# A change to a kernel

A Trainium2 kernel in Tile. Each change is traced through the code before it is run; then its result is given, and at the end why.

## The inputs

From the reference program:

~~~python
D_MODEL = 2048
BATCH = 1
SEQ = 256
DEPTH = 2
DEC_BATCH = 8
DEC_SEQ = 8
PAST_LEN = 2048
PAGE_SIZE = 128
N_MIXERS = 2
N_CONV_LAYERS = (DEPTH + 1) // 2
N_ATTN_LAYERS = DEPTH // 2
CONV_WIDTH = 31
CONV_STATE = CONV_WIDTH - 1
WINDOWS = (128, 512, 2048)
DILATIONS = (1, 4, 16)
N_GROUPS = 3
HEAD_DIM = 128
HEADS_PER_GROUP = D_MODEL // (2 * HEAD_DIM)
GROUP_WIDTH = HEADS_PER_GROUP * HEAD_DIM
QKV_WIDTH = N_GROUPS * 3 * GROUP_WIDTH
D_FF = 4 * D_MODEL
RMS_EPS = 1e-6
LN_EPS = 1e-5
NEG_INF = -1e30
SCALE = HEAD_DIM ** -0.5
kernel_name = "conformer_conv_dilated_swa_hybrid_step"
_first_inputs = setup_inputs
_narrow_inputs = setup_inputs
~~~

The reference program's inputs, by name, type and shape:

~~~text
x_prompt: float32 [1, 256, 2048]
x_sample: float32 [8, 8, 2048]
state_conv: float32 [1, 8, 30, 2048]
cache_kv_w128: float32 [1, 8, 128, 2, 8, 128]
cache_kv_w512: float32 [1, 8, 512, 2, 8, 128]
cache_kv_w2048: float32 [1, 8, 2048, 2, 8, 128]
norm_mix: float32 [2, 2048]
norm_mlp: float32 [2, 2048]
norm_final: float32 [2048]
conv_w_pw1: float32 [1, 2048, 4096]
conv_b_pw1: float32 [1, 4096]
conv_w_dw: float32 [1, 31, 2048]
conv_b_dw: float32 [1, 2048]
conv_ln_g: float32 [1, 2048]
conv_ln_b: float32 [1, 2048]
conv_w_pw2: float32 [1, 2048, 2048]
conv_b_pw2: float32 [1, 2048]
attn_w_qkv: float32 [1, 2048, 9216]
attn_w_o: float32 [1, 1024, 2048]
mlp_w1: float32 [2, 2048, 8192]
mlp_w2: float32 [2, 8192, 2048]
~~~

## The kernel

This version passes the check below. Parts that the changes do not touch are left out, as marked.

~~~python
from contextlib import ExitStack
import concourse.bass as bass
import concourse.tile as tile
from concourse import mybir
from concourse._compat import with_exitstack
import concourse._compat as _compat
def _warn_once_fixed(msg, *args, **kwargs):
    kwargs.pop("level", None)
    pass
_compat.warn_once_per_call_stack = _warn_once_fixed
_compat.log.warn_once_per_call_stack = _warn_once_fixed
try:
# ... lines 13 to 16 left out
F32 = mybir.dt.float32
# ... lines 18 to 20 left out
OP = mybir.AluOpType
AX = mybir.AxisListType
D = 2048
KB = D // 128
SEQ = 256
NB = 8
NS = 8
T = SEQ + NB * NS
H = 8
G = 3
CW = 31
HALO = CW - 1
SEG = HALO + 8
NSEG = T // 8
RMS_EPS = 1e-6
LN_EPS = 1e-5
NEG = -1e30
# ... lines 38 to 44 stand in the diff
V_MIX = (0, 16)
V_MLP = (32, 48)
V_FIN = 64
V_BPW1 = 80
V_BDW = 112
V_LNG = 128
V_LNB = 144
V_BPW2 = 160
V_N = 176
C_ID = 0
C_I2 = 128
C_SEL = 192
C_MN = 200
# ... lines 58 to 64 stand in the diff
def decoder_step(ctx: ExitStack, tc: tile.TileContext, I, O):
    nc = tc.nc
    pe, act, dve, pool, sp = nc.tensor, nc.scalar, nc.vector, nc.gpsimd, nc.sync
    consts = ctx.enter_context(tc.tile_pool(name="consts", bufs=1))
    rings = ctx.enter_context(tc.tile_pool(name="rings", bufs=3))
    small = ctx.enter_context(tc.tile_pool(name="small", bufs=2))
    big = ctx.enter_context(tc.tile_pool(name="big", bufs=1))
    tmps = [tc.tile_pool(name="tmp", bufs=2)]
    tmp = tmps[0].__enter__()
    psum = ctx.enter_context(tc.tile_pool(name="psum", bufs=3, space=bass.MemoryType.PSUM))
    x = consts.tile([128, KB, T], F32, name="x")
    vecs = consts.tile([128, V_N], F32, name="vecs")
    act.dma_start(vecs[:, :V_BPW1], I["vecs"][:, :V_BPW1])
    ones = consts.tile([128, 128], F32, name="ones")
    pool.memset(ones, 1.0)
    cst = consts.tile([128, C_N], F32, name="cst")
    ident = cst[:, C_ID:C_ID + 128]
# ... lines 82 to 85 left out
    def mm_tile():
        return psum.tile([128, 512], F32, name="mm", bufs=3)
    def s_tile():
        return psum.tile([128, 512], F32, name="s", bufs=3)
    def o_tile():
        return psum.tile([128, 1024], F32, name="o", bufs=1)
    def load(src, units=16):
        raw = rings.tile([128, 2048], F32, name="raw", bufs=4)
        sp.dma_start(raw[:, :units * 128], src)
        return raw
    def split(raw, u0, units):
        n = units * 128
        wh = rings.tile([128, 1024], F32R, name="wh", bufs=4)
        wl = rings.tile([128, 1024], F32R, name="wl", bufs=4)
        r = raw[:, u0 * 128:u0 * 128 + n]
        act.activation(wh[:, :n], r, AF.Copy)
        dve.tensor_sub(wl[:, :n], r, wh[:, :n])
        return wh, wl
    class Chunk:
        def __init__(self, src, units=16):
            self.raw, self.units, self.parts = load(src, units), units, {}
        def part(self, p):
# ... lines 108 to 110 left out
        def __getitem__(self, u):
            wh, wl = self.part(u // 8)
# ... lines 113 to 116 left out
        pe.matmul(ps, wh, xh, start=start, stop=False)
        pe.matmul(ps, wh, xl, start=False, stop=False)
        pe.matmul(ps, wl, xh, start=False, stop=stop)
    def split_in(hi, lo, src, scale=None):
        if scale is None:
            act.activation(hi, src, AF.Copy)
            dve.tensor_sub(lo, src, hi)
        else:
            act.activation(hi, src, AF.Copy, scale=scale)
            dve.scalar_tensor_tensor(lo, src, scale, hi, op0=OP.mult, op1=OP.subtract)
    tiny = consts.tile([128, 2], F32, name="tiny")
    def rsqrt(out, v, after=None, temps=None):
        if after is not None:
            act.activation(tiny[:, 0:1], after, AF.Sqrt)
        s, y = temps or (tmp.tile([128, T], F32, name="q", bufs=2) for _ in range(2))
        act.activation(s, v, AF.Sqrt)
        if after is not None:
# ... lines 134 to 136 left out
        dve.scalar_tensor_tensor(s, s, -0.5, v, op0=OP.mult, op1=OP.mult)
        dve.scalar_tensor_tensor(out, s, 1.5, y, op0=OP.add, op1=OP.mult)
    def tokens(acc, n, eps):
        ps = s_tile()
        rs = small.tile([128, 4, 4], F32, name="rs", bufs=1)
        v, y, u, w = (rs[:, i, :3] for i in range(4))
        dve.memset(rs, 1.0)
        for i in range(3):
            m = min(128, T - 128 * i)
            pe.matmul(ps[:m, i:i + 1], acc[:, 128 * i:128 * i + m], ones[:, :1], start=True, stop=True)
        dve.tensor_scalar(rs[:, 0, :2], ps[:, :2], 1.0 / n, eps, op0=OP.mult, op1=OP.add)
        dve.tensor_scalar(rs[:64, 0, 2:3], ps[:64, 2:3], 1.0 / n, eps, op0=OP.mult, op1=OP.add)
# ... lines 149 to 151 left out
        dve.scalar_tensor_tensor(w, u, -0.5, v, op0=OP.mult, op1=OP.mult)
        dve.scalar_tensor_tensor(u, w, 1.5, y, op0=OP.add, op1=OP.mult)
        dg = tmp.tile([128, T], F32, name="q", bufs=2)
        for i in range(3):
            m = min(128, T - 128 * i)
            dve.tensor_scalar(dg[:m, 128 * i:128 * i + m], ident[:m, :m], u[:m, i:i + 1], None, op0=OP.mult)
        pr = s_tile()
        for i in range(3):
            m = min(128, T - 128 * i)
            pe.matmul(pr[:, 128 * i:128 * i + m], ones[:m], dg[:m, 128 * i:128 * i + m], start=True, stop=True)
        return pr[:, :T]
    class Norm:
        def __init__(self, gain):
            self.gain = gain
            self.acc = small.tile([128, T], F32, name="acc", bufs=1)
            self.n = 0
        def add(self, kb, sq=None, eng=dve):
            if self.n == 0:
                act.activation(self.acc, x[:, kb], AF.Square)
            else:
                if sq is None:
                    sq = tmp.tile([128, T], F32, name="sq", bufs=2)
                act.activation(sq, x[:, kb], AF.Square)
                eng.tensor_add(self.acc, self.acc, sq)
            self.n += 1
# ... lines 177 to 194 left out
    if True:
# ... lines 196 to 198 left out
        al = big.tile([128, KB, T], F32R, name="al")
# ... lines 200 to 218 left out
        with tc.tile_pool(name="conv", bufs=1) as conv:
# ... lines 220 to 226 left out
                    sts[q] = conv.tile([128, 4, NB * HALO], F32, name="st", bufs=2)
# ... lines 228 to 242 left out
            def glu_steps(f):
                box = {}
                def half(j, k):
                    def go():
                        if f == 0:
                            if k == 0:
                                box[j] = conv.tile([128, T], F32, name="pacc", bufs=4)
                                dve.tensor_mul(box[j], ps0[j], r0)
                            return
                        if f == 1 and k == 0:
                            box["w"] = w1[j]
                            box[j] = mm_tile()[:, :T]
                        elif k == 0:
                            box["w"] = Chunk(I["pw1"][2 * f + j])
                            box[j] = mm_tile()[:, :T]
                        for kt in range(8 * k, 8 * k + 8):
                            mm3(box[j], box["w"][kt], ah[:, kt], al[:, kt], kt == 0, kt == KB - 1)
# ... lines 260 to 285 left out
            def tap_steps(fs):
# ... lines 287 to 313 left out
                def tap(k):
                    def go():
                        n = max(0, n_pe - PE_FIRST)
                        pool_taps(k)
                        pe_taps(PE_FIRST + n * k // n_dve, PE_FIRST + n * (k + 1) // n_dve)
                        for f in fs:
                            a = seg(box[f][:, :T])
                            if k:
                                dve.scalar_tensor_tensor(a, win(f, k), dw(f, k), a, op0=OP.mult, op1=OP.add)
                            elif f < 2:
                                dve.tensor_scalar(a, win(f, k), dw(f, k), None, op0=OP.mult)
                            else:
                                dve.scalar_tensor_tensor(a, win(f, k), dw(f, k), seg(negm), op0=OP.mult, op1=OP.add)
                    return go
                def end():
                    for f in fs:
# ... lines 330 to 332 left out
                        if f == 0:
                            ps = s_tile()
                            pe.matmul(ps[:, :T], ones, d[:, 0], start=True, stop=True)
                            act.activation(negm, ps[:, :T], AF.Copy, scale=-1.0 / 128)
                        if f < 2:
                            dve.tensor_add(d[:, f], d[:, f], negm)
                        sq = tmp.tile([128, T], F32, name="sq", bufs=2)
                        act.activation(sq, d[:, f], AF.Square)
                        pe.matmul(stats[:, :T], ones, d[:, f], start=(f == 0), stop=(f == KB - 1))
                        pe.matmul(stats[:, 512:512 + T], ones, sq, start=(f == 0), stop=(f == KB - 1))
# ... lines 343 to 345 left out
            for fs in units + [None]:
                main = [g for f in fs for g in glu_steps(f)] if fs else []
                weave(main, prev)
                prev = (tap_steps(fs) if fs[0] < KB - 2 else tap_steps(fs[:1]) + tap_steps(fs[1:])) if fs else []
        e1 = small.tile([128, T], F32, name="acc", bufs=1)
        v = tmp.tile([128, T], F32, name="sg", bufs=2)
        t = tmp.tile([128, T], F32, name="sq", bufs=2)
        act.activation(e1, stats[:, :T], AF.Copy, scale=1.0 / D)
        dve.tensor_scalar(v, stats[:, 512:512 + T], 1.0 / D, LN_EPS, op0=OP.mult, op1=OP.add)
        dve.tensor_mul(t, e1, e1)
        dve.tensor_sub(v, v, t)
        rstd = small.tile([128, T], F32, name="r", bufs=1)
        rsqrt(rstd, v, gates[-1][:, :1])
        dve.tensor_mul(e1, e1, rstd)
        tb = big.tile([128, KB, T], F32, name="bl")
        ps4 = [mm_tile()[:, :T] for _ in range(3)] + [s_tile()[:, :T]]
        def pw2a(q):
            if q < 0:
                return
            w = Chunk(I["pw2a"][q])
            for j in range(4):
                kt = 4 * q + j
                for ob in range(4):
                    mm3(ps4[ob], w[4 * j + ob], ah[:, kt], al[:, kt], kt == 0, kt == KB - 1)
        for kb in range(KB):
# ... lines 371 to 373 left out
            sg = tmp.tile([128, T], F32, name=("sg", "q", "sq")[kb % 3], bufs=2)
# ... lines 375 to 379 left out
            split_in(ah[:, kb], al[:, kb], t)
        bh = big.tile([128, KB, T], F32R, name="bh")
        bl = big.tile([128, KB, T], F32R, name="bl")
        norm = Norm(V_MLP[0])
        def pw2_out(ob, ps):
            dve.scalar_tensor_tensor(x[:, ob], ps, vec(V_BPW2 + ob), x[:, ob], op0=OP.add, op1=OP.add)
            norm.split(ob, bh, bl)
            norm.add(ob)
        pw2a(3)
        for ob in range(4):
            pw2_out(ob, ps4[ob])
        for ob in range(4, KB):
            w = Chunk(I["pw2b"][ob - 4])
            ps = mm_tile()[:, :T]
            for kt in range(KB):
                mm3(ps, w[kt], ah[:, kt], al[:, kt], kt == 0, kt == KB - 1)
            pw2_out(ob, ps)
    def product(src, hi, lo):
        w = Chunk(src)
        ps = mm_tile()[:, :T]
# ... lines 400 to 402 left out
    def four(src, ps4, hi, lo, norm):
        for q in range(4):
            w = Chunk(src[q])
            for j in range(4):
# ... lines 407 to 409 left out
                for ob in range(4):
                    mm3(ps4[ob], w[4 * j + ob], hi[:, kt], lo[:, kt], kt == 0, kt == KB - 1)
    def mlp(layer, norm, done):
        hh = big.tile([128, KB, T], F32R, name="ah")
        hl = big.tile([128, KB, T], F32R, name="al")
        for hc in range(4):
            ps4 = []
            for ob in range(KB):
                if layer == 1 and hc == 0 and ob < 4:
                    if ob == 0:
                        ps4 = [t_()[:, :T] for t_ in (mm_tile, mm_tile, s_tile, s_tile)]
                        four(I["w1a_1"], ps4, bh, bl, norm)
                    ps = ps4[ob]
                else:
                    ps = product(I[f"w1_{layer}"][hc * KB + ob], bh, bl)
                if hc == 0 and ob == 0 and layer == 0:
                    norm.finish()
                t = tmp.tile([128, T], F32, name="sg", bufs=2)
                q = tmp.tile([128, T], F32, name="q", bufs=2)
                dve.scalar_tensor_tensor(t, ps, 0.0, norm.r, op0=OP.max, op1=OP.mult)
                act.activation(q, t, AF.Square)
                split_in(hh[:, ob], hl[:, ob], q)
            for ob in range(KB):
                ps = product(I[f"w2_{layer}"][hc, ob], hh, hl)
                dve.tensor_add(x[:, ob], x[:, ob], ps)
                if hc == 3:
                    done(ob)
    nxt = Norm(V_MIX[1])
    def done0(ob):
        nxt.split(ob, bh, bl)
        nxt.add(ob)
    mlp(0, norm, done0)
    norm = nxt
    tmps[0].__exit__(None, None, None)
    tmp = None
# ... lines 445 to 455 stand in the diff
        B = {}
        def diag(g, c):
            z = zz[:, g * 1024 + c:g * 1024 + c + 1]
            return bass.AP(tensor=z.tensor, offset=z.offset, ap=[list(z.ap[0]), [136, 8], [1, 8]])
        class Stream:
            AHEAD = 3
            def __init__(self):
                self.todo, self.later = [], []
            def add(self, pe_, post=None, chunk=None, part=0):
                self.todo.append((pe_, post, chunk, part))
            def run(self):
                halves = []
                for _, _, c, p in self.todo:
                    if c is not None and (c, p) not in halves:
                        halves.append((c, p))
                order = []
                for c, _ in halves:
                    if c not in order:
                        order.append(c)
                nload = nsplit = 0
                def loads(upto):
                    nonlocal nload
                    while nload < min(upto, len(order)):
                        order[nload].load()
                        nload += 1
                for pe_, post, c, p in self.todo:
                    need = halves.index((c, p)) if c is not None else nsplit - 1 - self.AHEAD
                    while nsplit < min(need + 1 + self.AHEAD, len(halves)):
                        k, q = halves[nsplit]
                        loads(order.index(k) + 1)
# ... lines 486 to 493 stand in the diff
                for f in self.later:
                    f()
        class Late:
            def __init__(self, src, units=16):
                self.src, self.units, self.parts, self.raw = src, units, {}, None
                self.parts_n = -(-units // 8)
            def load(self):
                self.raw = load(self.src, self.units)
            def part(self, p):
                if p not in self.parts:
                    self.parts[p] = split(self.raw, 8 * p, min(8, self.units - 8 * p))
                return self.parts[p]
            def __getitem__(self, u):
                wh, wl = self.part(u // 8)
                c = (u % 8) * 128
                return wh[:, c:c + 128], wl[:, c:c + 128]
        def softmax_tail(S, m, rows):
            l = small.tile([128, 1], F32, name="l")
# ... lines 512 to 523 stand in the diff
                    v = B[h, 2, g]
                    E["vt", g] = ps = s_tile()
                    for kb in range(2):
                        pe.transpose(ps[:, kb * 128:kb * 128 + 128], v[:, kb * 128:kb * 128 + 128], ident)
                    pe.transpose(ps[:64, 256:384], v[:, SEQ:], ident)
                def post():
# ... lines 530 to 542 stand in the diff
                        pe.matmul(ps[:64, g * 64:g * 64 + 64], B[h, 0, g][:, SEQ:], B[h, 1, g][:, SEQ:], start=True,
                                  stop=True)
                def post():
                    E["S"] = S = ap.tile([64, NKEY + NNEW], F32, name="S")
# ... lines 547 to 554 stand in the diff
                def go():
                    if i == 1:
                        both = o_tile()
                    for gs in gss:
                        E["ps", i, gs] = ps = s_tile() if i == 0 else both[:, 512 * (gs[0] // 2):512 * (gs[0] // 2) + 512]
                        for a, g in enumerate(gs):
                            pe.matmul(ps[:, a * n:a * n + n], B[h, 0, g][:, i * 128:i * 128 + 128], B[h, 1, g][:, :n],
                                      start=True, stop=True)
                def post():
                    if i == 0:
                        sp_ = ap.tile([128, 1536], F32, name="Sp")
                        E["Sp"], E["ptp"] = sp_[:, :768], sp_[:, 768:].rearrange("p (a b) -> p a b", b=128)
                    S = E["Sp"]
                    done = 0
                    for gs in gss:
                        w = len(gs) * n
                        dve.tensor_add(S[:, done:done + w], E["ps", i, gs][:, :w], cb[:, off + done:off + done + w])
                        done += w
# ... lines 573 to 588 stand in the diff
                    for c in range(3 * n):
                        g, kb = divmod(c, n)
                        pe.matmul(ps[:, :128], E["vn"][:, g, kb], E["ptp"][:, c], start=(c == 0), stop=(c == 3 * n - 1))
# ... lines 592 to 604 stand in the diff
                    done = last and (k == 2 or p == 1)
                    def go():
                        if first and p == 0:
                            E["qk"] = ps = s_tile()
                            pe.matmul(ps[:, :n], idb, cb[:, B_MS + c0:B_MS + c0 + n], start=True, stop=False)
                        ps = E["qk"]
                        wh, wl = c.part(p)
                        for j in range(nb):
                            pe.matmul(ps[:, :n], qpad[:, g, b0 + j], wh[:, j * n:j * n + n], start=False, stop=False)
                            pe.matmul(ps[:, :n], qpad[:, g, b0 + j], wl[:, j * n:j * n + n], start=False,
                                      stop=(done and j == nb - 1))
                        if done:
                            E["out", k] = ps
                    def post():
                        ps, S = E["out", k], E["S"]
# ... lines 620 to 638 stand in the diff
                        c = (t0 + t) * 128
                        pe.transpose(ps[:, t * 64:t * 64 + 64], E["S"][:, c:c + 128], ident[:64, :64])
                def post():
# ... lines 642 to 649 stand in the diff
                        c = NKEY + g * 64
                        pe.transpose(ps[:64, g * 64:g * 64 + 64], E["S"][:, c:c + 64], ident[:64, :64])
# ... lines 652 to 661 stand in the diff
                        E["o"] = o_tile()
# ... lines 663 to 677 stand in the diff
                    for g in range(G):
# ... lines 679 to 723 stand in the diff
                c = Late(I["qkv"][h, j])
                box = {}
                def quarter(q, c=c, j=j, box=box):
                    def go():
                        if q == 0:
                            box["ps"] = mm_tile()[:, :T]
# ... lines 730 to 746 stand in the diff
                    quarter(q)
            return L
        def wo_steps():
            L = []
            for j in range(8):
                c = Late(I["woa"][j], 2 * HA)
                for a in range(2):
                    for q in range(2):
                        def go(j=j, a=a, c=c, q=q):
                            if q == 0:
                                B["wo", j, a] = mm_tile()[:, :T]
                            for k in range(4 * q, min(4 * q + 4, HA)):
                                mm3(B["wo", j, a], c[a * HA + k], oh[:, k], ol[:, k], k == 0, k == HA - 1)
                        def post(j=j, a=a):
                            ob = 2 * j + a
# ... lines 762 to 784 stand in the diff
            ps = mm_tile()[:, :T]
# ... lines 786 to 792 stand in the diff
    fin = []
    def done1(ob):
        if ob == 0:
            fin.append(big.tile([128, KB, T], F32, name="bh"))
        xg = fin[0]
        nxt.add(ob)
        act.activation(xg[:, ob], x[:, ob], AF.Copy, scale=vec(V_FIN + ob))
# ... lines 800 to 802 left out
    r1 = small.tile([128, T], F32, name="r", bufs=1)
    act.activation(r1, pr, AF.Copy)
    for q in range(8):
        s2 = slice(2 * q, 2 * q + 2)
        (pool if q in (3, 6) else dve).tensor_tensor(xg[:, s2], xg[:, s2], r1[:, None, :].to_broadcast([128, 2, T]),
                                                     op=OP.mult)
        (act if q % 2 else sp).dma_start(O["y"][:, s2], xg[:, s2])
def _masks():
    import numpy as np
    import ml_dtypes
    cst = np.zeros((128, C_N), np.float32)
    cst[:, C_ID:C_ID + 128] = np.eye(128)
    cst[:, C_I2:C_I2 + 64] = np.concatenate([np.eye(64), np.eye(64)])
# ... lines 816 to 822 stand in the diff
        for s in range(NS):
            p = 8 * b + s
            for g in range(G):
                for s2 in range(s + 1):
                    if (s - s2) % DILATIONS[g] == 0:
# ... lines 828 to 834 stand in the diff
                if (q - k) % DILATIONS[g] == 0 and q - k <= WINDOWS[g]:
                    mp[q // 128, q % 128, g, k] = 0
# ... lines 837 to 843 stand in the diff
def _layout(i):
    import numpy as np
    c = np.ascontiguousarray
    def cols(v):
        return v.reshape(-1, 128).T
    def tiles(w):
        k, n = w.shape
        return w.reshape(k // 128, 128, n // 128, 128).transpose(2, 1, 0, 3)
    a = {}
    xs = np.concatenate([i["x_prompt"].reshape(SEQ, D), i["x_sample"].reshape(NB * NS, D)])
    a["xT"] = c(xs.reshape(T, KB, 128).transpose(2, 1, 0))
    wdw = i["conv_w_dw"][0].reshape(CW, KB, 128).transpose(2, 1, 0).reshape(128, KB * CW)
    a["vecs"] = c(np.concatenate(
        [cols(i["norm_mix"][0]), cols(i["norm_mix"][1]), cols(i["norm_mlp"][0]), cols(i["norm_mlp"][1]),
         cols(i["norm_final"]), cols(i["conv_b_pw1"][0]), cols(i["conv_b_dw"][0]), cols(i["conv_ln_g"][0]),
         cols(i["conv_ln_b"][0]), cols(i["conv_b_pw2"][0])], axis=1))
    a["wdw"] = c(wdw)
    a["st"] = c(i["state_conv"][0].reshape(NB, HALO, KB, 128).transpose(3, 2, 0, 1).reshape(128, KB, NB * HALO))
    pw1 = tiles(i["conv_w_pw1"][0])
    a["pw1"] = c(pw1.reshape(2, KB, 128, KB, 128).transpose(1, 0, 2, 3, 4).reshape(2 * KB, 128, 2048))
    pw2 = tiles(i["conv_w_pw2"][0])
    a["pw2a"] = c(pw2[:4].reshape(4, 128, 4, 4, 128).transpose(2, 1, 3, 0, 4).reshape(4, 128, 2048))
    a["pw2b"] = c(pw2[4:].reshape(12, 128, 2048))
    for n in range(2):
        w1 = tiles(i["mlp_w1"][n])
        a[f"w1_{n}"] = c(w1.reshape(64, 128, 2048))
# ... lines 870 to 877 stand in the diff
    k0 = i["cache_kv_w128"][0][:, :, 0]
    a["k0"] = c(k0.transpose(2, 3, 0, 1).reshape(H, 128, 1024))
# ... lines 880 to 893 stand in the diff
def kernel(**inputs):
    import numpy as np
# ... lines 896 to 902 stand in the diff
        decoder_step(tc, I, O)
    r = _run(nc, [arrays], core_ids=[0]).results[0]
    c = np.ascontiguousarray
    y = r["out_y"].transpose(2, 1, 0).reshape(T, D)
    cp = c(r["out_cp"].transpose(2, 1, 0).reshape(1, 1, HALO, D))
    cs = c(r["out_cs"].reshape(128, KB, NB, HALO).transpose(2, 3, 1, 0).reshape(1, NB, HALO, D))
    kv = r["out_kv"].transpose(2, 4, 1, 0, 3)
    out = [c(y[:SEQ].reshape(1, SEQ, D)), c(y[SEQ:].reshape(NB, NS, D)), cp, cs]
    for g in range(G):
        keep = min(WINDOWS[g], SEQ)
        out.append(c(kv[g, SEQ - keep:SEQ].reshape(1, 1, keep, 2, H, 128)))
        out.append(c(kv[g, SEQ:].reshape(1, NB, NS, 2, H, 128)))
    return tuple(out)
~~~

## The check

Each version is built for the chip and then run in the instruction-level simulator with its race detector on. The run must end, and the outputs must be finite and agree with the reference within bounds. A version can fail by a data race, a semaphore race, a deadlock, NaN or inf, wrong values, a read of memory that it has not written, or a refusal by the build. The simulator fills memory that was never written with NaN and refuses most reads of bytes that still belong to an earlier tile. Tile gives a tile its slot at its first write; tiles of one tag take their slots in the order in which the code first writes them, while other ready work may be reordered; a deadlock over slots is found when the kernel is built.

## Change 1, to the kernel above

~~~diff
--- before.py
+++ after.py
@@ -38,7 +38,9 @@
 SCALE = 128 ** -0.5
 WINDOWS = (128, 512, 2048)
 DILATIONS = (1, 4, 16)
-NKEY = 1664
+QKV_ORDER = ((0, 2), (2, 0), (2, 1), (2, 2), (1, 0), (1, 1), (1, 2), (0, 0), (0, 1))
+NKEY = 768
+NPE = 640
 NNEW = 192
 HA = 7
 PE_FIRST = 2
@@ -58,7 +60,7 @@
 C_N = C_MN + NNEW
 B_ID = 0
 B_MS = 128
-B_MP = B_MS + NKEY
+B_MP = B_MS + NPE
 B_N = B_MP + 1152
 CV_TAPS = {14: (11, 12), 15: (11, 12)}
 @with_exitstack
@@ -445,11 +447,12 @@
     with tc.tile_pool(name="attn", bufs=1) as ap:
         oo = big.tile([128, 2, H, T], F32R, name="ah")
         oh, ol = oo[:, 0], oo[:, 1]
-        zz = big.tile([128, 3 * 1024 + 13 * 128], F32R, name="al")
-        qpad = zz[:, :3072].rearrange("p (g b c) -> p g b c", g=3, b=NB)
-        pt = zz[:, 3072:].rearrange("p (t c) -> p t c", t=13)
-        dve.tensor_scalar(zz[:, :3072].rearrange("p (a b) -> p a b", b=128),
-                          ones[:, None, :].to_broadcast([128, 24, 128]), 0.0, None, op0=OP.mult)
+        zz = ap.tile([128, 2 * 1024 + 5 * 128], F32R, name="zz")
+        qpad = zz[:, :2048].rearrange("p (g b c) -> p g b c", g=2, b=NB)
+        pt = zz[:, 2048:].rearrange("p (t c) -> p t c", t=5)
+        dve.tensor_scalar(zz[:, :2048].rearrange("p (a b) -> p a b", b=128),
+                          ones[:, None, :].to_broadcast([128, 16, 128]), 0.0, None, op0=OP.mult)
+        spread = big.tile([128, 5, 1024], F32, name="al")
         cb = ap.tile([128, B_N], BF, name="cb")
         pool.dma_start(cb, I["cb"])
         idb = cb[:, B_ID:B_ID + 128]
@@ -486,8 +489,10 @@
                         k.part(q)
                         loads(order.index(k) + (5 if q == k.parts_n - 1 else 4))
                         nsplit += 1
-                    if pe_ is not None:
-                        pe_()
+                    if pe_ is None:
+                        post()
+                        continue
+                    pe_()
                     last, self.later = self.later, ([post] if post is not None else [])
                     for f in last:
                         f()
@@ -512,12 +517,51 @@
             act.activation(S, S, AF.Exp, bias=m[:rows], accum_out=l[:rows])
             dve.reciprocal(l[:rows], l[:rows])
             dve.tensor_scalar(S, S, l[:rows], None, op0=OP.mult)
-        def side(h):
+        todo = []
+        def add(pos, pe_, post=None, chunk=None, part=0):
+            todo.append((pos, len(todo), (pe_, post, chunk, part)))
+        E2 = {}
+        slots = [0]
+        def piece(kind, h, b, at):
+            n = slots[0]
+            slots[0] += 1
+            t = spread[:, n % 4]
+            def fetch():
+                sp.dma_start(t, I[kind + "2"][h, b])
+            def mult():
+                wide = spread[:, 4]
+                pool.partition_broadcast(wide, E2[kind, h, b // 4][32 * (b % 4):32 * (b % 4) + 1, :])
+                pool.tensor_mul(t, t, wide)
+            def total():
+                if b == 0:
+                    E2["sum", kind, h] = ap.tile([128, NB * NS], F32, name="t" + kind, bufs=2)
+                dve.tensor_reduce(E2["sum", kind, h][:, 8 * b:8 * b + 8], t.rearrange("p (a c) -> p a c", a=8),
+                                  axis=AX.X, op=OP.add)
+            add(at - 2.9, None, fetch)
+            add(at, None, mult)
+            add(at + 4, None, total)
+        def row(kind, h, half, src):
+            r = E2[kind, h, half] = ap.tile([128, 1024], F32, name="R", bufs=2)
+            for j in range(4):
+                b = 4 * half + j
+                sp.dma_start(r[32 * j:32 * j + 1, :], src[8 * b:8 * b + 8, :])
+        def scores2(h, t0):
+            def go():
+                E2["qT", h] = ps = s_tile()
+                pe.transpose(ps[:64, :128], B[h, 0, 2][:, SEQ:], ident)
+            def post():
+                q = ap.tile([64, 128], F32, name="qT")
+                act.activation(q, E2["qT", h][:64, :128], AF.Copy)
+                for half in range(2):
+                    row("k", h, half, q)
+            add(t0 + 6, go, post)
+            for b in range(NB):
+                piece("k", h, b, t0 + 8.2 + 1.75 * b)
+        def side(h, t0):
             E = {}
-            L = []
-            def step(w, pe_, post=None, chunk=None, part=0):
-                L.append((w, (pe_, post, chunk, part)))
-            def v_t(g):
+            def step(pos, pe_, post=None, chunk=None, part=0):
+                add(t0 + pos, pe_, post, chunk, part)
+            def v_t(pos, g):
                 def go():
                     if g == 0:
                         E["vn"] = ap.tile([128, 3, 3, 128], F32, name="vn")
@@ -530,13 +574,13 @@
                     ps, vn = E["vt", g], E["vn"]
                     act.activation(vn[:, g, 0:2], ps[:, :256].rearrange("p (a b) -> p a b", a=2), AF.Copy)
                     act.activation(vn[:64, g, 2], ps[:64, 256:384], AF.Copy)
-                step(.3, go, post)
+                step(pos, go, post)
             def q_fill():
-                for g in range(G):
+                for g in range(2):
                     q = B[h, 0, g][:, SEQ:].rearrange("p (b s) -> p b s", b=NB)
                     act.activation(diag(g, 0), q, AF.Copy)
                     dve.tensor_sub(diag(g, 64), q, diag(g, 0))
-            def new_s():
+            def new_s(pos):
                 def go():
                     E["new"] = ps = s_tile()
                     for g in range(G):
@@ -547,8 +591,16 @@
                     E["m"] = small.tile([64, 8], F32, name="m")
                     dve.tensor_add(S[:, NKEY:], E["new"][:64, :NNEW], cst[:64, C_MN:C_MN + NNEW])
                     dve.tensor_reduce(E["m"][:, 0:1], S[:, NKEY:], axis=AX.X, op=OP.max)
-                step(.3, go, post)
-            def p_s(i):
+                step(pos, go, post)
+            def scores2_in(pos):
+                def go():
+                    E["s2"] = ps = s_tile()
+                    pe.transpose(ps[:64, :128], E2["sum", "k", h], ident)
+                def post():
+                    act.activation(E["S"][:, NPE:NKEY], E["s2"][:64, :128], AF.Copy)
+                    dve.tensor_reduce(E["m"][:, 3:4], E["s2"][:64, :128], axis=AX.X, op=OP.max)
+                step(pos, go, post)
+            def p_s(pos, i):
                 n = 128 * (i + 1)
                 off = B_MP + (0 if i == 0 else 384)
                 gss = ((0, 1, 2),) if i == 0 else ((0, 1), (2,))
@@ -573,16 +625,16 @@
                     m = small.tile([128, 1], F32, name="mx")
                     dve.tensor_reduce(m, S[:, :3 * n], axis=AX.X, op=OP.max, negate=True)
                     softmax_tail(S[:, :3 * n], m, 128)
-                step(.3, go, post)
-            def p_t(i, c0):
+                step(pos, go, post)
+            def p_t(pos, i, c0):
                 def go():
                     E["pt", i, c0] = ps = s_tile()
                     for c in range(3):
                         pe.transpose(ps[:, c * 128:c * 128 + 128], E["Sp"][:, (c0 + c) * 128:(c0 + c + 1) * 128], ident)
                 def post():
                     act.activation(E["ptp"][:, c0:c0 + 3], E["pt", i, c0][:, :384].rearrange("p (a b) -> p a b", a=3), AF.Copy)
-                step(.3, go, post)
-            def p_o(i):
+                step(pos, go, post)
+            def p_o(pos, i):
                 n = i + 1
                 def go():
                     E["po"] = ps = s_tile()
@@ -592,13 +644,13 @@
                 def post():
                     cs = slice(i * 128, i * 128 + 128)
                     split_in(oh[:, h, cs], ol[:, h, cs], E["po"][:, :128])
-                step(.3, go, post)
-            C0 = {0: (0, 512), 2: (512, 128), 3: (640, 512), 5: (1152, 512)}
-            def qk(k):
-                c = Late(I["k0"][h], 8) if k == 2 else Late(I["k1"][h, k] if k < 2 else I["k2"][h, k - 3])
-                first, last = k in C0, k in (1, 2, 4, 6)
-                c0, n = C0[k if first else k - 1]
-                g = (1, 1, 0, 2, 2, 2, 2)[k]
+                step(pos, go, post)
+            C0 = {0: (0, 512), 2: (512, 128)}
+            def qk(k, *pos):
+                c = Late(I["k0"][h], 8) if k == 2 else Late(I["k1"][h, k])
+                first, last = k in C0, k in (1, 2)
+                c0, n = C0[k if first else 0]
+                g = (1, 1, 0)[k]
                 nb = 8 if k == 2 else 2
                 def half(p):
                     b0 = 0 if k == 2 else (0 if first else 4) + 2 * p
@@ -620,19 +672,14 @@
                         act.activation(S[:, c0:c0 + n], ps[:64, :n], AF.Copy)
                         dve.tensor_add(S[:, c0:c0 + n], ps[64:128, :n], S[:, c0:c0 + n])
                         dve.tensor_reduce(E["m"][:, k:k + 1], S[:, c0:c0 + n], axis=AX.X, op=OP.max)
-                    step(1.25, go, post if done else None, c, p)
+                    step(pos[p], go, post if done else None, c, p)
                 for p in range(c.parts_n):
                     half(p)
             def s_soft():
-                m = E["m"]
                 n = small.tile([64, 1], F32, name="mn")
-                dve.tensor_max(m[:, 3:4], m[:, 0:1], m[:, 1:2])
-                dve.tensor_max(m[:, 5:6], m[:, 2:3], m[:, 4:5])
-                dve.tensor_max(m[:, 7:8], m[:, 6:7], m[:, 3:4])
-                dve.tensor_max(m[:, 0:1], m[:, 7:8], m[:, 5:6])
-                dve.tensor_scalar(n, m[:, 0:1], -1.0, None, op0=OP.mult)
+                dve.tensor_reduce(n, E["m"][:, 0:4], axis=AX.X, op=OP.max, negate=True)
                 softmax_tail(E["S"], n, 64)
-            def s_t(t0, n):
+            def s_t(pos, t0, n):
                 def go():
                     E["st", t0] = ps = s_tile()
                     for t in range(n):
@@ -642,8 +689,8 @@
                     pv = E["st", t0][:, :n * 64].rearrange("p (t c) -> p t c", t=n)
                     act.activation(pt[:, t0:t0 + n, 0:64], pv, AF.Copy)
                     dve.tensor_sub(pt[:, t0:t0 + n, 64:128], pv, pt[:, t0:t0 + n, 0:64])
-                step(.3, go, post)
-            def n_t():
+                step(pos, go, post)
+            def n_t(pos):
                 def go():
                     E["nt"] = ps = s_tile()
                     for g in range(G):
@@ -652,10 +699,10 @@
                 def post():
                     E["pn"] = pn = ap.tile([64, NNEW], F32, name="pn")
                     act.activation(pn, E["nt"][:64, :NNEW], AF.Copy)
-                step(.3, go, post)
-            def pv(t):
+                step(pos, go, post)
+            def pv(pos, t):
                 if t % 2 == 0:
-                    E["v", t // 2] = Late(I["v"][h, t // 2]) if t < 12 else Late(I["v6"][h], 8)
+                    E["v", t // 2] = Late(I["v"][h, t // 2]) if t < 4 else Late(I["v0"][h], 8)
                 c = E["v", t // 2]
                 def go():
                     if t == 0:
@@ -663,15 +710,15 @@
                     for wi, w in enumerate(c.part(t % 2)):
                         for a in range(2):
                             pe.matmul(E["o"][:, a * 512:a * 512 + 512], pt[:, t], w[:, a * 512:a * 512 + 512],
-                                      start=(t == 0 and wi == 0), stop=(t == 12 and wi == 1))
-                step(1.25, go, None, c, t % 2)
+                                      start=(t == 0 and wi == 0), stop=(t == 4 and wi == 1))
+                step(pos, go, None, c, t % 2)
             def s_red():
                 om = ap.tile([128, NB, 128], F32, name="Sp")
                 E["orr"] = ap.tile([128, 128], F32, name="orr")
                 dve.tensor_tensor(om, E["o"].rearrange("p (b d) -> p b d", b=NB),
                                   sel[:, :, None].to_broadcast([128, NB, 128]), op=OP.mult)
                 dve.tensor_reduce(E["orr"], om.rearrange("p b d -> p d b"), axis=AX.X, op=OP.add)
-            def s_out():
+            def s_out(pos):
                 def go():
                     E["so"] = ps = s_tile()
                     pe.matmul(ps[:, :64], E["orr"], i2, start=True, stop=False)
@@ -679,45 +726,44 @@
                         pe.matmul(ps[:, :64], E["vn"][:64, g, 2], E["pn"][:, g * 64:g * 64 + 64], start=False,
                                   stop=(g == G - 1))
                 def post():
-                    split_in(oh[:, h, SEQ:], ol[:, h, SEQ:], E["so"][:, :64])
-                step(.3, go, post)
+                    E["os"] = ap.tile([128, 64], F32, name="os")
+                    dve.tensor_copy(E["os"], E["so"][:, :64])
+                    if last:
+                        s_end()
+                step(pos, go, post)
+            def s_end():
+                dve.tensor_add(E["os"], E["os"], E2["sum", "v", h])
+                split_in(oh[:, h, SEQ:], ol[:, h, SEQ:], E["os"])
+            last = h == H - 1
             for g in range(G):
-                v_t(g)
-            step(0, None, q_fill)
-            new_s()
-            p_s(0)
-            qk(0)
-            p_t(0, 0)
-            qk_late = len(L)
-            qk(1)
-            L.insert(qk_late + 1, None)
-            p_o_at = qk_late + 1
-            n0 = len(L)
-            p_o(0)
-            L[p_o_at] = L.pop()
-            p_s(1)
-            qk(2)
-            qk(3)
-            p_t(1, 0)
-            p_t(1, 3)
-            qk(4)
-            p_o(1)
-            qk(5)
-            qk(6)
-            step(2, None, None)
-            step(1, None, s_soft)
-            step(5, None, None)
-            s_t(0, 8)
-            s_t(8, 5)
-            n_t()
-            step(1.5, None, None)
-            for t in range(13):
-                pv(t)
-            step(.5, None, None)
-            step(4 if h < H - 1 else 6, None, s_red)
-            s_out()
-            step(0, None, None)
-            return L
+                v_t(.3 * g, g)
+            step(.9, None, q_fill)
+            new_s(1)
+            scores2_in(1.3)
+            p_s(1.6, 0)
+            qk(0, 2.5, 3.5)
+            qk(1, 4.6, 5.6)
+            p_t(5, 0, 0)
+            qk(2, 6.6)
+            p_o(7.2, 0)
+            p_s(8.2, 1)
+            step(8.8, None, s_soft)
+            p_t(12.3, 1, 0)
+            p_t(12.6, 1, 3)
+            s_t(13, 0, 5)
+            n_t(13.3)
+            p_o(15.5, 1)
+            t2 = 12.2 if last else 22.4
+            step(t2 - 3, None, lambda: row("v", h, 0, E["S"][:, NPE:NKEY]))
+            step(t2 - 3 if last else t2 - .5, None, lambda: row("v", h, 1, E["S"][:, NPE:NKEY]))
+            for b in range(NB):
+                piece("v", h, b, t0 + t2 + (2 if last else 1.75) * b)
+            for t in range(5):
+                pv(17 + 2.2 * t, t)
+            step(28, None, s_red)
+            s_out(31.5)
+            if not last:
+                step(39.5, None, s_end)
         def qkv_steps(h):
             L = []
             for j in range(9):
@@ -730,17 +776,17 @@
                         for kt in range(4 * q, 4 * q + 4):
                             mm3(box["ps"], c[kt], bh[:, kt], bl[:, kt], kt == 0, kt == KB - 1)
                     def post():
-                        r, g = 2 - j // 3, j % 3
+                        r, g = QKV_ORDER[j]
                         ps = box["ps"]
                         if h == 0 and j == 0:
                             w3 = ap.tile([128, 3, T], F32, name="Sp")
                             norm.finish([w3[:, i] for i in range(3)])
-                        t = ap.tile([128, T], F32, name=f"{'qkv'[r]}{g}")
+                        t = ap.tile([128, T], F32, name=f"{'qkv'[r]}{g}", bufs=2 if j == 0 else 1)
                         if r == 0:
                             dve.scalar_tensor_tensor(t, ps, SCALE, norm.r, op0=OP.mult, op1=OP.mult)
                         else:
                             dve.tensor_mul(t, ps, norm.r)
-                            pool.dma_start(O["kv"][h, r - 1, g], t)
+                            sp.dma_start(O["kv"][h, r - 1, g], t)
                         B[h, r, g] = t
                     L.append((go, post if q == 3 else None, c, q // 2))
                 for q in range(4):
@@ -762,23 +808,18 @@
                             dve.tensor_add(x[:, ob], x[:, ob], B["wo", j, a])
                         L.append((go, post if q else None, c, (a * HA + (6 if q else 3)) // 8))
             return L
-        def merge(main, L):
-            total = sum(w for w, _ in L) or 1
-            i, done = 0, 0.0
-            for w, st_ in L:
-                S.add(*st_)
-                done += w
-                while i < len(main) and i < done / total * len(main):
-                    S.add(*main[i])
-                    i += 1
-            for m in main[i:]:
-                S.add(*m)
         norm2 = Norm(V_MLP[1])
         with tc.manual_schedule():
+            for h in range(H + 1):
+                for i, st in enumerate(qkv_steps(h) if h < H else wo_steps()):
+                    add(36 * h + i, *st)
+                if h < H:
+                    scores2(h, 36 * h)
+                if h:
+                    side(h - 1, 36 * h)
             S = Stream()
-            for h in range(H):
-                merge(qkv_steps(h), side(h - 1) if h else [])
-            merge(wo_steps(), side(H - 1))
+            for _, _, st in sorted(todo, key=lambda e: e[:2]):
+                S.add(*st)
             S.run()
         w = Chunk(I["wob"])
         for ob in range(KB):
@@ -786,7 +827,7 @@
             mm3(ps, w[ob], oh[:, HA], ol[:, HA], True, True)
             dve.tensor_add(x[:, ob], x[:, ob], ps)
             norm2.split(ob, bh, bl)
-            norm2.add(ob, ap.tile([128, T], F32, name=f"q{ob % 3}"), pool)
+            norm2.add(ob, ap.tile([128, T], F32, name=f"k{ob % 3}"), pool)
         norm = norm2
     nxt = Norm(V_FIN)
     tmp = ctx.enter_context(tc.tile_pool(name="tmp2", bufs=2))
@@ -816,7 +857,7 @@
     for p in range(128):
         cst[p, C_SEL + p % 64 // 8] = 1.0
     mn = np.full((64, G, 64), NEG, np.float32)
-    ms = np.full((128, NKEY), NEG, np.float32)
+    ms = np.full((128, NPE), NEG, np.float32)
     ms[64:] = 0
     mp = np.full((2, 128, G, 256), NEG, np.float32)
     for b in range(NB):
@@ -828,7 +869,6 @@
                         mn[p, g, 8 * b + s2] = 0
             ms[p, [r for r in range(512) if r % 4 == s % 4 and r >= s]] = 0
             ms[p, [512 + r for r in range(128) if r >= s]] = 0
-            ms[p, 640 + 128 * s:768 + 128 * s] = 0
     for q in range(256):
         for g in range(G):
             for k in range(q + 1):
@@ -837,7 +877,7 @@
     cst[:64, C_MN:] = mn.reshape(64, NNEW)
     cb = np.zeros((128, B_N), np.float32)
     cb[:64, B_ID:B_ID + 64] = np.eye(64)
-    cb[:, B_MS:B_MS + NKEY] = ms
+    cb[:, B_MS:B_MS + NPE] = ms
     cb[:, B_MP:B_MP + 384] = mp[0][:, :, :128].reshape(128, 384)
     cb[:, B_MP + 384:] = mp[1].reshape(128, 768)
     return cst, cb.astype(ml_dtypes.bfloat16)
@@ -870,8 +910,9 @@
         if n == 1:
             a["w1a_1"] = c(w1[:4].reshape(4, 128, 4, 4, 128).transpose(2, 1, 3, 0, 4).reshape(4, 128, 2048))
         a[f"w2_{n}"] = c(i["mlp_w2"][n].reshape(4, KB, 128, KB, 128).transpose(0, 3, 2, 1, 4).reshape(4, KB, 128, 2048))
-    w = i["attn_w_qkv"][0].reshape(KB, 128, G, 3, H, 128)[:, :, :, ::-1]
-    a["qkv"] = c(w.transpose(4, 3, 2, 1, 0, 5).reshape(H, 9, 128, 2048))
+    w = i["attn_w_qkv"][0].reshape(KB, 128, G, 3, H, 128)
+    a["qkv"] = c(w.transpose(4, 2, 3, 1, 0, 5)[:, [g for _, g in QKV_ORDER], [r for r, _ in QKV_ORDER]]
+                 .reshape(H, 9, 128, 2048))
     w = i["attn_w_o"][0].reshape(H, 128, KB, 128)
     a["woa"] = c(w[:HA].reshape(HA, 128, 8, 2, 128).transpose(2, 1, 3, 0, 4).reshape(8, 128, 2 * HA * 128))
     a["wob"] = c(w[HA].reshape(128, 2048))
@@ -880,14 +921,12 @@
     k1 = i["cache_kv_w512"][0][:, :, 0].reshape(2, 4, 512, H, 128)
     a["k1"] = c(k1.transpose(3, 0, 4, 1, 2).reshape(H, 2, 128, 2048))
     c2 = i["cache_kv_w2048"][0].reshape(NB, 128, 16, 2, H, 128)[:, :, :NS]
-    k2 = c2[:, :, :, 0].reshape(2, 4, 128, 2, 4, H, 128)
-    a["k2"] = c(k2.transpose(5, 3, 0, 6, 1, 4, 2).reshape(H, 4, 128, 2048))
+    a["k2"] = c(c2[:, :, :, 0].transpose(3, 0, 1, 2, 4).reshape(H, NB, 128, 1024))
+    a["v2"] = c(c2[:, :, :, 1].transpose(3, 0, 4, 2, 1).reshape(H, NB, 128, 1024))
     v1 = i["cache_kv_w512"][0][:, :, 1].reshape(NB, 4, 128, H, 128).transpose(3, 1, 2, 0, 4)
     v0 = i["cache_kv_w128"][0][:, :, 1].reshape(NB, 1, 128, H, 128).transpose(3, 1, 2, 0, 4)
-    v2 = c2[:, :, :, 1].transpose(3, 2, 1, 0, 4)
-    v = np.concatenate([v1, v0, v2], axis=1)
-    a["v"] = c(v[:, :12].reshape(H, 6, 2, 128, 1024).transpose(0, 1, 3, 2, 4).reshape(H, 6, 128, 2048))
-    a["v6"] = c(v[:, 12].reshape(H, 128, 1024))
+    a["v"] = c(v1.reshape(H, 2, 2, 128, 1024).transpose(0, 1, 3, 2, 4).reshape(H, 2, 128, 2048))
+    a["v0"] = c(v0.reshape(H, 128, 1024))
     a["cst"], a["cb"] = _masks()
     return a
 _OUT = {"y": (128, KB, T), "cp": (128, KB, HALO), "cs": (128, KB, NB * HALO), "kv": (H, 2, G, 128, T)}
@@ -896,7 +935,7 @@
     import concourse.bacc as _bacc
     from concourse.bass_utils import run_bass_kernel_spmd as _run
     arrays = _layout({k: np.asarray(v) for k, v in inputs.items()})
-    nc = _bacc.Bacc("TRN2", target_bir_lowering=False, num_devices=1)
+    nc = _bacc.Bacc("TRN2", target_bir_lowering=False, num_devices=1, dynamic_dma_scratch_size=2048)
     I = {k: nc.dram_tensor(k, v.shape, mybir.dt.from_np(v.dtype), kind="ExternalInput").ap() for k, v in arrays.items()}
     O = {k: nc.dram_tensor("out_" + k, s, F32, kind="ExternalOutput").ap() for k, s in _OUT.items()}
     with tile.TileContext(nc) as tc:
~~~

### Trace

**Step 1. The diff, hunk by hunk.**
- Constants: `NKEY` 1664 to 768, `NPE` = 640, `QKV_ORDER` added; `B_MP`, `B_N` shrink.
- `zz` moves from `big` tag "al" to pool `ap` (2688 columns); `spread` [128, 5, 1024] takes "al". `qpad` has 2 groups, `pt` 5 blocks.
- `Stream.run`: a step with `pe_ is None` calls `post()` at once and does not flush `later`.
- New `add`, `piece`, `row`, `scores2`: tags "R" (2), "tk"/"tv" (2), "qT"; pool broadcast and multiply, DVE reduce.
- `side` gets positions; `scores2_in`, `s_end` and tag "os" are new; `qk` has 3 chunks and `pv` 5 tiles.
- `qkv_steps`: new order, "q2" with 2 slots, kv stores on sp.
- `merge` is replaced by a sort on position; final `norm2.add` uses the k tags.
- Masks and layout follow; DMA scratch is 2048.

**Step 2. Space.** "al" held `[128, 16, 320]` F32R = 20480 bytes; `spread` is 5*1024*4 = 20480. In `ap`: `zz` +10752, "R" +8192, "qT" +512, "tk"/"tv" +1024, "os" +256, second "q2" +1280, together +22016. "S" loses 3584 and `cb` 2048, so growth is 16384. If scratch falls from 16384 to 2048, 14336 comes back, leaving 2048 more. The visible tiles are consts 23296, rings 65536, big 81920, small about 2880, attn 53248: 226880 against about 227,200. That leaves about 300 bytes. Lines 82 to 85 and others are left out, so the total cannot be fully closed; the visible part fits.

**Step 3. Column order and layout.** Does j=0 fetch the weight that `post` names? `transpose(4, 2, 3, 1, 0, 5)` gives (H, G, 3, 128, KB, 128), and the adjacent index lists pick `[g, r]` per j. j=0 is r=0, g=2, named "q2". The store uses `r - 1`, so k is 0 and v is 1, as before. The layout agrees.

**Step 4. Group 2 arithmetic.** `k2[h, b]` is [key, (s, d)]; `row` flattens 8 tokens of `qT` to (s, d). The product reduced over the last 128 gives [key, 8b+s], which `scores2_in` transposes into `S[:, 640:768]`. For v, `v2` is [d, (s, key)] and the row is (s, key), giving [d, token], the layout of `os`. Maximum columns: `new_s` writes 0, `qk` writes 1 and 2, `scores2_in` writes 3; `s_soft` reads 0:4. The removed mask line kept residue s, and the new data pairs s with s. The values agree.

**Step 5. Reuse of `spread`.** Is a slot fetched over before its `total`? Fetch of n is at `at - 2.9`, total of n-4 at `at + 4`, so `at` must advance by at least 6.9 in four pieces. k pieces advance 4*1.75 = 7. From k b=4 (15.2) to v b=0 (22.4) is 7.2. For the last head the step is 2, giving 8. v b=4 at 29.4 to the next k b=0 at 44.2 is ample. The 0.1 margin suffices because the sort is exact. `wide` is written and read within one `mult`; the Trainium skill's GPSIMD page says consecutive Pool instructions are no barrier between Q7 cores, so the read of `wide` needs a semaphore, which Tile derives from the overlap on the tile.

**Step 6. "R", two slots.** k rows are written after position 6, read at 8.2 to 13.45 and 15.2 to 20.45. v rows come at 19.4 and 21.9, after the respective last readers. The next k rows come at 42, after 34.65. For head 7 both v rows come at 9.2, and `s_soft` is at 8.8. No slot cycle appears.

**Step 7. Immediate None steps.** Does `s_soft` at 8.8 overtake a pending post it needs? `qk(2)` at 6.6 is flushed by main step 7. `p_s(1)` at 8.2 is pending, but it touches "Sp", not "S". `q_fill` at .9 needs j=8 of the previous head, whose post is flushed by the main step at 0. `s_red` at 28 follows `pv` at 25.8, and `orr` is ready for 31.5. These hold.

**Step 8. QKV tiles.** The new q2 is written around position 4, while `p_s(1)` at 8.2 still reads the old one: two slots cover that. v0 is rewritten around 8, after `v_t` at 0; k0 around 20, after 8.2. "vn" is read at 31.5 and rewritten after 36.

**Step 9. Rings.** At 2.5 a `qk` half comes between main steps 2 and 3 of one half, and the split three ahead takes that half's slot. PE step 3 needs only the already split half, so the ACT split waits on PE and PE waits on nothing later. At 4.6 and 5.6 beside `wo` half uses at 4, 5, 6 the halves needed are again split already. No cycle is found.

**Step 10. The handover from head 6 to `wo`.** When is `oh[:, 6, SEQ:]` written? `side(h - 1, 36 * h)` is called for head 6 with h = 7, so t0 = 252. `last = h == H - 1` is false for 6. So `step(39.5, None, s_end)` puts `s_end` at 252 + 39.5 = 291.5. The only write of those columns is now `split_in(oh[:, h, SEQ:], ol[:, h, SEQ:], E["os"])` inside `s_end`; the `s_out` post writes just `os`.

The `wo` steps are added with `add(36 * h + i, *st)` at h = 8, so at 288 + i. i=0 is j=0, a=0, q=0 and reads k = 0..3. i=1 is q=1 with `range(4, min(8, 7))`, k = 4, 5, 6, and calls `mm3(..., oh[:, k], ol[:, k], ...)` over all T columns. It sits at 289. i=3, at 291, reads k=6 again. Both precede 291.5.

Could the write happen earlier some other way? The v pieces of head 6 have b=7 at 252+22.4+12.25 = 286.65 and total at 290.65, so even the summand is unfinished at 289. Nothing clears `oo`: after `oo = big.tile(..., name="ah")` the visible code writes it only through `p_o` (columns 0:256) and `s_end`. `Stream.run` emits `pe_()` in list order under `manual_schedule`, so PE reads the 64 sample columns of head 6 before their first write. Tile cannot make a reader wait for a write traced after it; it sees a write after a read. Those bytes were last used by `hh` of the first mlp under tag "ah".

For head 5, `s_end` is at 216+39.5 = 255.5, long before 288. Head 7 is read only by `wob`, after `S.run()`. Only head 6 is late.

**Step 11. Remaining places.** `k0` to `k2` tags in `norm2.add` are free by then, with each k tag's stores tracked. `row` copies [8, 128] into [1, 1024], equal counts; the Trainium skill does not say whether a builder objects. Partition starts 0, 32, 64, 96 for the broadcast input are likewise not settled.

**Step 12. Weighing.** The read in step 10 is certain in every schedule, since emission order fixes it. Space and operand forms are possible refusals without a line proving them. The forecast is a read of `oh[:, 6, SEQ:]` and `ol[:, 6, SEQ:]` by the first `wo` product while those bytes are unwritten in the new tile and still carry the earlier tile's data.

Verdict before the run: it reads memory that it has not written, or goes out of bounds (chance of passing: 4 in 100).

### Result

The version read memory that it had not written, or went out of bounds.

~~~text
RuntimeError: Attempt to read data for sbuf tensor ah_12621 (id: 1387) accessed memory that's potentially conflicting with
  - ah_4525 (line 415, id: 598)
~~~

## Trying a fix

Step 10 found this: `ah_12621` is `oo`, and `ah_4525` is likely `hh`, both under tag "ah". Head 6's `s_end` stands at 291.5, after `wo` reads k = 6 at 289 and 291. The `wo` steps must start later.

~~~diff
--- before.py
+++ after.py
@@ -813,5 +813,5 @@
             for h in range(H + 1):
                 for i, st in enumerate(qkv_steps(h) if h < H else wo_steps()):
-                    add(36 * h + i, *st)
+                    add(36 * h + i + (4 if h == H else 0), *st)
                 if h < H:
                     scores2(h, 36 * h)
~~~

The `wo` steps now run from 292 to 323, so the first read of k = 6, at 293, follows `s_end` at 291.5. Four is the period of a `wo` chunk, so its halves keep their phase against head 7's side steps. The last `s_out`, at 319.5, is still flushed at 320. No tile grows. The risk is numerics or a hazard in the new broadcast or row copies that the stopped run hid. Chance of passing: 80 in 100.

The patched version passed the check.

The run confirms that the order was the fault and that the new space use, row copies and broadcasts pass; it was not run on a chip. The patch cures the fault. It gives up the overlap of `wo` with head 7's side steps from 288 up to 292. Step i=0 reads only k = 0..3 and did not need the delay. No other printed place needs the same mend.

## Why change 1 failed

The deciding order comes from the code: `Stream.run` emits the sorted list in order. Tile then gives a reader no wait for a write that is traced after it. Before the change, `merge` placed all of head 6's side steps among head 7's `qkv_steps`, and `s_out`'s own post did the split, so the columns were written before any `wo` step. A chip would be harmed as well, since the product would take old mlp values.

The trace in hindsight. The forecast was right, and step 10 decided it; its positions recount, as do the byte sums of step 2 and the slot margins of steps 5 and 6. Step 2 rested partly on left-out lines. Step 11 left two forms open, the `[8, 128]` to `[1, 1024]` copy and the broadcast from partitions 0, 32, 64 and 96. The patched version keeps both, and the space use, so the check accepts them.

To carry over. When a change moves the last write of a buffer into a later scheduled step, compute its absolute position for every head, and compare it with the first reader in the next phase, above all for the head just before the handover; on a tie, compare the order of adding. A `post` of a step with a `pe_` is emitted only after the `pe_()` of the next such step, so it has to be placed there and not at its own position.
